# A change to a kernel

A Trainium2 kernel in Tile. Each change is traced through the code before it is run; then its result is given, and at the end why.

## The inputs

From the reference program:

~~~python
D_MODEL = 1024
BATCH = 1
SEQ = 256
DEPTH = 1
MOBA_HEADS = 8
MOBA_HEAD_DIM = 64
MOBA_WIDTH = MOBA_HEADS * MOBA_HEAD_DIM
MOBA_ROT_DIM = MOBA_HEAD_DIM // 4
MOBA_BLOCK = 256
MOBA_TOPK = 3
MOBA_Q_CHUNK = 128
MLA_HEADS = 8
MLA_NOPE = 64
MLA_ROPE = 32
MLA_V = 64
MLA_Q_LORA = 384
MLA_KV_LORA = 256
MLA_WIDTH = MLA_HEADS * MLA_V
MLA_Q_BLOCK = 128
ROPE_THETA = 500000.0
D_FF = 4 * D_MODEL
EPS = 1e-6
IN_WIDTH = 3 * MOBA_WIDTH + MLA_Q_LORA + MLA_KV_LORA + MLA_ROPE + 2 * D_MODEL
D_MIX = D_MODEL
D_A = D_MIX // 2
D_B = D_MIX - D_A
A_GROUPS = 8
A_GROUP_DIM = D_A // A_GROUPS
CHUNK = 128
B_HEADS = 8
HEAD_DIM = D_B // B_HEADS
DILATED_BRANCHES = ((128, 1), (512, 4), (2048, 16))
ROPE_THETA_2 = 10000.0
D_IN = 2 * D_A + 3 * D_B
N_KEYS = 128
N_EXPERTS = N_KEYS * N_KEYS
PEER_HEADS = 8
PEER_TOPK = 16
D_KEY = 256
PEER_TOKEN_BLOCK = 128
_drawn_inputs = setup_inputs
def setup_inputs(seed=0):
    out = dict(first_inputs(seed))
    for name, value in second_inputs(seed + 1).items():
        if name != "x":
            out[name + "_2"] = value
    return out
def setup_inputs(seed=0):
    import zlib
    import numpy as np
    out = dict(_drawn_inputs(seed))
    spreads = {}
    factors = {'b_gate': 8.0,
     'norm1_g_2': 3.334,
     'ln_v_g_2': 18.437,
     'ln_v_b_2': 17.411,
     'b_spatial_2': 18.636,
     'out_norm_a_g_2': 20.526,
     'out_norm_b_g_2': 18.256,
     'norm2_g_2': 14.881,
     'final_norm_g_2': 8.361}
    for name, (base, spread) in spreads.items():
        noise = np.random.default_rng([zlib.crc32(name.encode()), seed]).standard_normal(out[name].shape)
        drawn = base * np.exp(spread * noise) if base else spread * noise
        out[name] = __import__('jax').numpy.asarray(drawn.astype(out[name].dtype))
    for name, factor in factors.items():
        out[name] = (out[name] * factor).astype(out[name].dtype)
    return out
~~~

## The kernel

This version passes the check below. Parts that the changes do not touch are left out, as marked.

~~~python
from contextlib import ExitStack
import numpy as np
import concourse.bass as bass
import concourse.tile as tile
from concourse import mybir
from concourse._compat import with_exitstack
F32 = mybir.dt.float32
F32R = mybir.dt.float32r
I32 = mybir.dt.int32
U32 = mybir.dt.uint32
AF = mybir.ActivationFunctionType
OP = mybir.AluOpType
AX = mybir.AxisListType
PSUM = bass.MemoryType.PSUM
DRAM = bass.MemoryType.DRAM
P = 128
S = 256
TB = 2
D = 1024
KB = 8
EPS = 1e-6
NEG = -1.0e30
LOW = -3.0e38
NE = 16384
# ... lines 25 to 31 stand in the diff
C_R2 = C_DIL + 512
C_FREQ = C_R2 + 128
C_I50 = C_FREQ + 24
C_TOK = C_I50 + 50
C_N = C_TOK + 2
STAIR = [(0, 0, 1, 16), (16, 1, 1, 8), (24, 2, 1, 5), (29, 3, 1, 4), (33, 4, 1, 3), (36, 5, 3, 2), (42, 8, 8, 1)]
NCAND = 50
W1_BLOCKS = [(1536, 384), (1920, 288), (0, 512), (512, 512), (1024, 512)]
def constants():
    c = np.zeros((P, C_N), np.float32)
    q = np.arange(P)[:, None]
    k = np.arange(P)[None, :]
    c[:, C_CAUS + 128:C_CAUS + 256] = np.where(k <= q, 0.0, NEG)
    for tb in range(TB):
        i = tb * P + np.arange(P)[:, None]
        j = np.arange(S)[None, :]
        n = (np.abs(i - j) <= 64).astype(np.float64) + ((i - j) % 4 == 0) + ((i - j) % 16 == 0)
        c[:, C_DIL + tb * S:C_DIL + (tb + 1) * S] = np.where(n > 0, 8.0 * np.log(np.maximum(n, 1.0)), NEG)
    inv = np.float32(1.0) / (np.float32(10000.0) ** (np.arange(0, 64, 2, dtype=np.float32) / np.float32(64)))
    for tb in range(TB):
# ... lines 52 to 57 left out
    c[:, C_I50:C_I50 + NCAND] = np.arange(NCAND)
    c[:, C_TOK] = np.arange(P)
    c[:, C_TOK + 1] = P + np.arange(P)
    return c
@with_exitstack
def block_kernel(ctx: ExitStack, tc: tile.TileContext, a, out, dbg=None):
    nc = tc.nc
    vec, act, pe, pool = nc.vector, nc.scalar, nc.tensor, nc.gpsimd
    const = ctx.enter_context(tc.tile_pool(name="const", bufs=1))
    ring = ctx.enter_context(tc.tile_pool(name="ring", bufs=1))
    small = ctx.enter_context(tc.tile_pool(name="small", bufs=4))
    hp = ctx.enter_context(tc.tile_pool(name="hp", bufs=1))
    ps = ctx.enter_context(tc.tile_pool(name="ps", bufs=1, space=PSUM))
    dram = ctx.enter_context(tc.tile_pool(name="dram", bufs=1, space=DRAM))
    xres = dram.tile([P, TB, D], F32, name="xres")
    gd = dram.tile([NE * S, 1], F32, name="gd")
    def dump(name, t):
# ... lines 75 to 96 stand in the diff
        return got
# ... lines 98 to 104 stand in the diff
        if line[0]:
# ... lines 106 to 111 stand in the diff
        matmul(p, xl, yh, False, last)
    def split(p, h, l):
        act.activation(h, p, AF.Copy)
        vec.tensor_tensor(l, p, h.bitcast(F32), op=OP.subtract)
    def acc(shape):
        return ps.tile(shape, F32, name="acc", bufs=4)
    def mid(shape):
        return ps.tile(shape, F32, name="mid", bufs=2)
    def tps(shape):
        return ps.tile(shape, F32, name="tps", bufs=2)
    def rsqrt(s0, s1=0.0):
        x, x2, y, t, z = (small.tile([P, 1], F32, name=f"rs_{n}") for n in ("x", "x2", "y", "t", "z"))
        c = 0.375 * 0.375
        vec.tensor_scalar(x, s0, EPS, s1, op0=OP.add, op1=OP.add)
        vec.tensor_scalar(y.bitcast(I32), x.bitcast(I32), -0.5, float(0x5F3759DF), op0=OP.mult, op1=OP.add)
        vec.tensor_scalar(t, y, x, y, op0=OP.mult, op1=OP.mult)
        vec.tensor_scalar(t, t, -10.0 / 3.0, t, op0=OP.add, op1=OP.mult)
        vec.tensor_scalar(y, t, 5.0, y, op0=OP.add, op1=OP.mult)
        vec.tensor_scalar(x2, x, c, None, op0=OP.mult)
        vec.tensor_scalar(t, y, x2, y, op0=OP.mult, op1=OP.mult)
        vec.tensor_scalar(z, y, c, None, op0=OP.mult)
        vec.tensor_scalar(t, t, -10.0 / 3.0, t, op0=OP.add, op1=OP.mult)
        vec.tensor_scalar(z, t, 5.0, z, op0=OP.add, op1=OP.mult)
        return z
    def rstd(srcs, junk, n):
        s = small.tile([P, 2], F32, name="ssq")
        for i, src in enumerate(srcs):
            act.activation(junk[:, i * 512:i * 512 + src.shape[1]], src, AF.Square, scale=float(n) ** -0.5,
                           accum_out=s[:, i:i + 1])
        return rsqrt(s[:, 0:1], s[:, 1:2] if len(srcs) > 1 else 0.0)
    def parts(pl=hp):
        return (pl.tile([P, TB, KB, P], F32R, name="hh"), pl.tile([P, TB, KB, P], F32R, name="hl"))
    def gain_row(pl, name, n, tag="gain"):
        g = pl.tile([P, n], F32, name=tag, bufs=2 if tag == "gain" else 1)
        ap = a[name]
        act.dma_start(out=g[:, :n], in_=bass.AP(tensor=ap.tensor, offset=ap.offset, ap=[[0, P], [1, n]]))
        return g[:, :n]
    def transpose_split(src, nk, dsth, dstl):
        for k0 in range(0, nk, 4):
# ... lines 151 to 167 stand in the diff
            vec.scalar_tensor_tensor(y[:, c], pp[b], r, gain[:, c], op0=OP.mult, op1=OP.mult)
            vec.tensor_tensor(x[:, c], x[:, c], y[:, c], op=OP.add)
    def project(xh, xl, nk, blocks):
        for _ in projecting(xh, xl, nk, blocks):
            pass
    def projecting(xh, xl, nk, blocks, step=1):
        got = []
        for name, u0, units, w, emit in blocks:
            ws = []
            for n, pieces in enumerate(units):
                for (h, l), c in zip(weights(name, u0 + n, pieces), pieces):
                    ws += [(h[:, j:j + w], l[:, j:j + w]) for j in range(0, c, w)]
            got.append((ws, w, emit))
        for tb in range(TB):
            for ws, w, emit in got:
                p = acc([P, 512])
# ... lines 184 to 189 stand in the diff
    def rows_product(xh, xl, name, done):
        ws = [w for u in range(4) for w in weights(name, u)]
        for tb in range(TB):
            pp = [acc([P, 512]) for b in range(2)]
            for k in range(KB):
# ... lines 195 to 200 stand in the diff
            pass
    def stations(name, u, xh, xl, tile_, done):
        w = weights(name, u)
        p = tile_([P, 2, S])
        for n in range(2):
            for k in range(KB):
# ... lines 207 to 212 stand in the diff
    def rope(dst, src, cos, sin, nh, half, wk):
        c = cos.unsqueeze(1).to_broadcast([P, nh, half])
        s = sin.unsqueeze(1).to_broadcast([P, nh, half])
        x1, x2 = src[:, :, :half], src[:, :, half:]
        for d, y1, y2, op in ((dst[:, :, :half], x1, x2, OP.subtract), (dst[:, :, half:], x2, x1, OP.add)):
            t = wk.tile([P, 2, 8, 32], F32, name="rope_t", bufs=2)
            ta, tb_ = t[:, 0, :nh, :half], t[:, 1, :nh, :half]
            vec.tensor_tensor(ta, y1, c, op=OP.mult)
            vec.tensor_tensor(tb_, y2, s, op=OP.mult)
            vec.tensor_tensor(d, ta, tb_, op=op)
    def attention(wk, heads, masks, causal, filler):
        keys = [P if causal and tb == 0 else S for tb in range(TB)]
        cols = [slice(tb * keys[0], tb * keys[0] + keys[tb]) for tb in range(TB)]
        blocks = [(0, 0), (0, 1), (1, 1)] if causal else [(0, 0), (0, 1), (1, 0), (1, 1)]
        sm, po = {}, {}
        def scores_(i):
            q, k, v, scale, done = heads[i]
            p = mid([P, 512])
            s = sm[i] = wk.tile([P, 512], F32, name="at_s", bufs=3)
            m = small.tile([P, TB], F32, name="at_m")
            r = small.tile([P, TB], F32, name="at_r")
            for tb in range(TB):
                matmul(p[:, cols[tb]], q[:, tb, :], k[:, :keys[tb] // P, :], True, True)
            for tb in range(TB):
                vec.tensor_tensor_reduce(s[:, cols[tb]], p[:, cols[tb]], masks[tb], 1.0, LOW, op0=OP.add, op1=OP.max,
                                         accum_out=m[:, tb:tb + 1])
            vec.tensor_scalar(m, m, -scale, None, op0=OP.mult)
            for tb in range(TB):
                act.activation(s[:, cols[tb]], s[:, cols[tb]], AF.Exp, bias=m[:, tb:tb + 1], scale=scale,
                               accum_out=r[:, tb:tb + 1])
            vec.reciprocal(r, r)
            for tb in range(TB):
                vec.tensor_scalar(s[:, cols[tb]], s[:, cols[tb]], r[:, tb:tb + 1], None, op0=OP.mult)
        def turned(i):
            s = sm[i]
# ... lines 248 to 254 stand in the diff
            q, k, v, scale, done = heads[i]
            if i % 2 == 0:
                po[0] = acc([P, S])
            o, st = po[0][64 * (i % 2):64 * (i % 2) + 64], sm.pop(i)
            matmul(o, v(0), st[:, 0:2, :], True, False)
            if causal:
                matmul(o[:, P:], v(1), st[:, 2, :], False, True)
            else:
# ... lines 263 to 269 stand in the diff
            next(filler, None)
            turned(i)
            if i + 2 < len(heads):
# ... lines 273 to 288 stand in the diff
        c = float(np.sqrt(2.0 / np.pi))
        y = wk.tile([P, 512], F32, name="at_s", bufs=3)
        x = wk.tile([P, 4, P], F32, name="at_t", bufs=2).rearrange("p a b -> p (a b)")
        act.activation(y, p, AF.Square)
        act.activation(x, p, AF.Copy)
        vec.tensor_scalar(y, y, 0.044715, 1.0, op0=OP.mult, op1=OP.add)
        vec.tensor_tensor(y, y, x, op=OP.mult)
        act.activation(y, y, AF.Tanh, scale=c)
        vec.tensor_scalar(y, y, 0.5, 0.5, op0=OP.mult, op1=OP.add)
        vec.tensor_tensor(dst, y, x, op=OP.mult)
    p1 = ExitStack()
    xp = p1.enter_context(tc.tile_pool(name="xp", bufs=1))
    x = [xp.tile([P, D], F32, name=f"x{tb}") for tb in range(TB)]
    nc.sync.dma_start(out=x[0], in_=a["x"][0])
    g_pre = gain_row(xp, "g_pre_mix", D)
    ident = const.tile([P, P], F32, name="ident")
    act.dma_start(out=ident, in_=a["ident"])
    nc.sync.dma_start(out=x[1], in_=a["x"][1])
    b1 = ExitStack()
    wk = b1.enter_context(tc.tile_pool(name="wk1", bufs=1))
    b1b = ExitStack()
# ... lines 310 to 316 stand in the diff
    act.dma_start(out=tok, in_=a["consts"][:, C_I50:])
    post = const.tile([P, TB], I32, name="post")
    act.dma_start(out=post, in_=a["positions"])
    bgate = const.tile([P, 16], F32, name="bgate")
    act.dma_start(out=bgate, in_=a["b_gate"])
    gq = gain_row(wk, "g_q_norm", 384, tag="gq")
    gkv = gain_row(wk, "g_kv_norm", 256, tag="gkv")
    cqh = wkb.tile([P, TB, 4, P], F32R, name="oah")
    cql = wkb.tile([P, TB, 4, P], F32R, name="oal")
    ckh = wkb.tile([P, TB, 4, P], F32R, name="obh")
    ckl = wkb.tile([P, TB, 4, P], F32R, name="obl")
    krr = [wk.tile([P, 1, 32], F32, name=f"krr{tb}") for tb in range(TB)]
    qaT = wk.tile([P, TB, 4, P], F32, name="qaT")
    kaT = wk.tile([P, TB, 4, P], F32, name="kaT")
    va = wk.tile([P, TB, 512], F32, name="va")
    qbT = wk.tile([P, TB, 8, P], F32, name="qbT")
    kbT = wk.tile([P, TB, 8, P], F32, name="kbT")
    vb = wk.tile([P, TB, 512], F32, name="vb")
    def cnat(p):
        c = wk.tile([P, 512], F32, name="cnat", bufs=2)
        if p is not None:
            act.activation(c[:, :p.shape[1]], p, AF.Copy)
# ... lines 339 to 349 stand in the diff
            rope(c.rearrange("p (h d) -> p h d", h=8)[:, :, :16], p.rearrange("p (h d) -> p h d", h=8)[:, :, :16],
                 rcos[:, tb, 0:8], rsin[:, tb, 0:8], 8, 8, wk)
            heads_T(c, 4, P, dst[:, tb])
        return emit
    def emit_va(tb, p):
        act.activation(va[:, tb, :], p, AF.Copy)
    def emit_uq(b):
        def emit(tb, p):
            c = cnat(p)
            rope(c[:, :384].rearrange("p (h d) -> p h d", h=4)[:, :, 64:],
                 p.rearrange("p (h d) -> p h d", h=4)[:, :, 64:], rcos[:, tb, 8:24], rsin[:, tb, 8:24], 4, 16, wk)
            heads_T(c[:, :384], 4, 96, qbT[:, tb, 4 * b:4 * b + 4, :])
        return emit
    def emit_ukv(b):
        def emit(tb, p):
            pv = p.rearrange("p (h d) -> p h d", h=4)
            c = cnat(None)
            cv = c[:, :384].rearrange("p (h d) -> p h d", h=4)
            act.activation(cv[:, :, :64], pv[:, :, :64], AF.Copy)
# ... lines 369 to 372 left out
    whole = [(1024, 1024)] * 2
    project(hh, hl, KB, [(f"w_in_n{W1_BLOCKS[0][0]}", 0, [(768, 768)] * 2, 384, emit_cq)])
# ... lines 375 to 382 left out
    for tb in range(TB):
        vec.tensor_scalar(ang[:, tb, :], cst[:, C_FREQ:C_FREQ + 24], posf[:, tb:tb + 1], None, op0=OP.mult)
    vec.tensor_scalar(trn, ang, float(1.0 / (2.0 * np.pi)), 12582912.0, op0=OP.mult, op1=OP.add)
    vec.tensor_scalar(trn, trn, -12582912.0, None, op0=OP.add)
    rest = 2.0 * np.pi
    for bits in (8, 9, 9, 24):
# ... lines 389 to 391 left out
        vec.scalar_tensor_tensor(ang, trn, -c, ang, op0=OP.mult, op1=OP.add)
# ... lines 393 to 395 left out
    act.activation(rcos, ang, AF.Sin, scale=-1.0, bias=hpi)
    vec.tensor_scalar(bgate, bgate, 0.5, None, op0=OP.mult)
    project(hh, hl, KB, [(f"w_in_n{W1_BLOCKS[1][0]}", 0, [(576, 576)] * 2, 288, emit_ckv)])
    for b, emit in ((2, emit_rot(qaT)), (3, emit_rot(kaT)), (4, emit_va)):
        project(hh, hl, KB, [(f"w_in_n{W1_BLOCKS[b][0]}", 0, whole, 512, emit)])
    for b in range(2):
        project(ckh, ckl, 2, [("w_ukv", b, [(1024,)], 512, emit_ukv(b))])
        project(cqh, cql, 3, [("w_uq", b, [(768, 384)], 384, emit_uq(b))])
# ... lines 404 to 406 left out
    obl = wkb.tile([P, TB, 4, P], F32R, name="obl")
    caus = [cst[:, C_CAUS + 128:C_CAUS + 256], cst[:, C_CAUS:C_CAUS + 256]]
    gates = wkb.tile([P, 16, S], F32, name="gates")
    def out_parts(oh, ol):
        def done(n, p):
            split(p.rearrange("p (b t) -> p b t", b=TB), oh[:, :, n, :], ol[:, :, n, :])
        return done
    def gate_done(u, p):
        for n in range(2):
            act.activation(gates[:, 2 * u + n, :], p[:, n, :], AF.Tanh, scale=0.5, bias=bgate[:, 2 * u + n:2 * u + n + 1])
    def gating():
        for u in range(8):
            yield from stations("w_gate", u, hh, hl, acc, gate_done)
    def whole_head(t):
        return lambda h: t[:96, :, h, :]
    attention(wk, [head(pair(qaT), pair(kaT), va, h, 0.125, out_parts(oah, oal)) for h in range(8)]
              + [head(whole_head(qbT), whole_head(kbT), vb, h, 96.0 ** -0.5, out_parts(obh, obl)) for h in range(8)],
# ... lines 424 to 430 stand in the diff
        for n in range(2):
            n8 = 2 * u + n
            pp = [mid([P, S]), mid([P, S])]
            for p, oh, ol, base in ((pp[0], oah, oal, 0), (pp[1], obh, obl, 4)):
                for k in range(4):
                    h, l = (w[:, (base + k) * P:(base + k + 1) * P] for w in ws[n])
                    mm3(p, h, l, oh[:, :, k, :], ol[:, :, k, :], k == 0, k == 3)
            ma = wkb.tile([P, S], F32, name="ma", bufs=2)
            mb = wkb.tile([P, S], F32, name="mb", bufs=2)
            vec.scalar_tensor_tensor(ma, gates[:, n8, :], 1.0, pp[0], op0=OP.add, op1=OP.mult)
            vec.scalar_tensor_tensor(mb, gates[:, 8 + n8, :], 1.0, pp[1], op0=OP.add, op1=OP.mult)
            vec.tensor_tensor(ma, ma, mb, op=OP.add)
            mv = ma.rearrange("p (b t) -> p b t", b=TB)
            act.activation(mh[:, :, n8, :], mv, AF.Copy, scale=0.5)
            vec.scalar_tensor_tensor(ml[:, :, n8, :], mv, 0.5, mh[:, :, n8, :].bitcast(F32), op0=OP.mult, op1=OP.subtract)
    b1b.close()
    b1b = ExitStack()
    wk = b1b.enter_context(tc.tile_pool(name="wkm", bufs=1, side="right", reuse_waits="tile"))
    hh, hl = parts(wk)
    gpm = gain_row(wk, "g_post_mix", D)
# ... lines 451 to 459 stand in the diff
    NZ = 32
    gz = gd.rearrange("(n p f) o -> n p (f o)", p=P, n=NZ)
    zero = wk.tile([P, NE * S // (P * NZ)], F32, name="zero")
    vec.memset(zero, 0.0)
    def zeros(n0, n1):
        for n in range(n0, n1):
            after(last_raw[0], nc.sync.dma_start(out=gz[n], in_=zero))
    mf = {}
    def up_done(u, p):
        r = wk.tile([P, 2, S], F32, name="mr", bufs=2)
        act.activation(r, p, AF.Relu)
        vec.tensor_tensor(r, r, r, op=OP.mult)
        mf[u] = (wk.tile([P, 2, S], F32R, name="mfh", bufs=5), wk.tile([P, 2, S], F32R, name="mfl", bufs=5))
        split(r, *mf[u])
    def down(us, pp, done=None):
        ws = {u: weights("w_down", u) for u in us}
        for tt in ([[0], [1]] if len(us) > 1 else [[0, 1]]):
            for u in us:
                for n in range(2):
                    for tb in tt:
                        t = slice(tb * P, (tb + 1) * P)
                        for b in range(2):
# ... lines 482 to 493 stand in the diff
            t = slice(tb * P, (tb + 1) * P)
# ... lines 495 to 505 stand in the diff
    LAST = 4
    for u in range(16):
        if u >= 3 and u + 1 < 16:
            station("w_up", u - 3, hh, hl, mid, lambda v, p: up_done(v + 4, p))
        zeros(2 * u, 2 * u + 2)
        if pp is None:
            pp = [[acc([P, 512]) for b in range(2)] for tb in range(TB)]
        if u < 16 - LAST:
# ... lines 514 to 520 stand in the diff
    wk = b2.enter_context(tc.tile_pool(name="wk2", bufs=1, side="right", reuse_waits="tile"))
    qT = wk.tile([P, TB, 4, P], F32, name="qT")
    kT = wk.tile([P, TB, 4, P], F32, name="kT")
    vd = wk.tile([P, TB, 512], F32, name="vd")
    ua = wk.tile([P, TB, 512], F32, name="ua")
    vn = wk.tile([P, TB, 512], F32, name="vn")
    wsp = wk.tile([P, 8, P], F32, name="wsp")
    act.dma_start(out=wsp, in_=a["w_spatial"])
    bsp = const.tile([P, 8], F32, name="bsp")
    act.dma_start(out=bsp, in_=a["b_spatial"])
    skey = const.tile([P, 2, P], F32, name="skey")
    act.dma_start(out=skey, in_=a["sub_keys"])
    lng = gain_row(wk, "ln_v_g", 512, tag="lng")
    lnb = gain_row(wk, "ln_v_b", 512, tag="lnb")
    ong = gain_row(wk, "out_norm_g", 512, tag="ong")
    ong_t = wk.tile([P, 4], F32, name="ong_t")
    act.dma_start(out=ong_t, in_=a["out_norm_gt"])
    ones2 = wk.tile([P, 2], F32, name="ones2")
    vec.memset(ones2, 1.0)
    gn2 = gain_row(xp, "norm2_g", D)
    def emit_rot2(dst):
        def emit(tb, p):
# ... lines 543 to 546 left out
            heads_T(c, 4, P, dst[:, tb])
        return emit
    def emit_vd(tb, p):
        act.activation(vd[:, tb, :], p, AF.Copy)
    def emit_ua(tb, p):
        gelu(ua[:, tb, :], p, wk)
    def emit_v(tb, p):
# ... lines 554 to 559 left out
        r = rsqrt(mv[:, 1:2])
        vec.tensor_scalar(c, c, mv[:, 0:1], r, op0=OP.subtract, op1=OP.mult)
        vec.tensor_tensor(c, c, lng, op=OP.mult)
        vec.tensor_tensor(vn[:, tb, :], c, lnb, op=OP.add)
    mxh, mxl = parts(wk)
    xnh, xnl = parts()
    project(hh, hl, KB, [("w_in_2", 4, whole, 512, emit_rot2(qT)), ("w_in_2", 6, whole, 512, emit_rot2(kT))])
    project(hh, hl, KB, [("w_in_2", 8, whole, 512, emit_vd)])
    ssq = wk.tile([P, 2, TB], F32, name="mix_ssq")
    sq = wk.tile([P, 4, S], F32, name="mix_sq")
    def dilated(n, p):
        act.activation(sq[:, n, :], p, AF.Square)
        pv = p.rearrange("p (b t) -> p b t", b=TB)
        h, l = mxh[:, :, 4 + n, :], mxl[:, :, 4 + n, :]
        act.activation(h, pv, AF.Copy, scale=ong_t[:, n:n + 1])
        vec.scalar_tensor_tensor(l, pv, ong_t[:, n:n + 1], h.bitcast(F32), op0=OP.mult, op1=OP.subtract)
    def gated():
        for u, emit in ((2, emit_v), (0, emit_ua)):
# ... lines 578 to 622 stand in the diff
    HG = 2
    turns = [None]
    def turn_of(i):
        if turns[0] is not None:
            after(turns[0], i)
    def best16(vals, idx, src, n, first=False):
        w = pq.tile([P, P], F32, name="tk_w", bufs=2)
        i = vec.max(vals[:, 0:8], src)
        if first:
            turn_of(i)
        vec.max_index(idx[:, 0:8], vals[:, 0:8], src)
# ... lines 634 to 644 stand in the diff
    def rank(h, tb):
        if (h // HG, tb) not in halves:
            halves[h // HG, tb] = (pq.tile([P, HG, 2, 16], F32, name=f"hv{h // HG}{tb}"),
                                   pq.tile([P, HG, 2, 16], U32, name=f"hi{h // HG}{tb}"))
        hv, hi = halves[h // HG, tb]
        s = ranked.pop((h, tb))
# ... lines 651 to 673 stand in the diff
        turn_of(vec.tensor_scalar(hf[:, :, 0, :], hi[:, :, 0, :], 128.0, None, op0=OP.mult))
        turn_of(vec.tensor_copy(hf[:, :, 1, :], hi[:, :, 1, :]))
        cand = pq.tile([P, HG, NCAND], F32, name="cand")
        ecand = pq.tile([P, HG, NCAND], F32, name="ecand")
        for dst, src in ((cand, hv), (ecand, hf)):
            for o, i0, r, c in STAIR:
                turn_of(vec.tensor_tensor(dst[:, :, o:o + r * c].rearrange("p h (r c) -> p h r c", c=c),
                                          src[:, :, 0, i0:i0 + r].unsqueeze(3).to_broadcast([P, HG, r, c]),
                                          src[:, :, 1, 0:c].unsqueeze(2).to_broadcast([P, HG, r, c]), op=OP.add))
            yield
        sc = pq.tile([P, HG, 16], F32, name="sc16")
        pos = pq.tile([P, HG, 16], U32, name="pos")
        posf = pq.tile([P, HG, 16], F32, name="posf")
        ef = pq.tile([P, HG, 16], F32, name="ef")
        i50 = tok[:, :NCAND]
        for h in range(HG):
            best16(sc[:, h, :], pos[:, h, :], cand[:, h, :], NCAND)
            yield
        vec.tensor_copy(posf, pos)
        for h in range(HG):
            for k in range(16):
                junk = pq.tile([P, NCAND], F32, name="ejunk", bufs=3)
                vec.scalar_tensor_tensor(junk, i50, posf[:, h, k:k + 1], ecand[:, h, :], op0=OP.is_equal,
                                         op1=OP.mult, accum_out=ef[:, h, k:k + 1])
                if k % 8 == 7:
                    yield
        lin = pq.tile([P, HG, 16], U32, name="lin", bufs=8)
        turns[0] = vec.tensor_scalar(lin, ef, float(S), tok[:, NCAND + tb:NCAND + tb + 1], op0=OP.mult, op1=OP.add)
        gw = pq.tile([P, HG, 16], F32, name="gw", bufs=8)
        vec.tensor_tensor(gw, sc, sc[:, :, 0:1].to_broadcast([P, HG, 16]), op=OP.subtract)
        act.activation(gw, gw, AF.Exp)
        gs = pq.tile([P, HG], F32, name="gs")
        vec.tensor_reduce(gs, gw, axis=AX.X, op=OP.add)
        vec.reciprocal(gs, gs)
        vec.tensor_tensor(gw, gw, gs.unsqueeze(2).to_broadcast([P, HG, 16]), op=OP.mult)
        halves[g, tb] = (lin, gw)
        yield
    waiting = [[]]
    def scatter(h, tb):
        if waiting:
            waiting[0].append((h, tb))
            return
        lin, gw = halves[h // HG, tb]
        for k in range(16):
            d = pool.indirect_dma_start(
                out=gd, out_offset=bass.IndirectOffsetOnAxis(ap=lin[:, h % HG, k:k + 1], axis=0),
                in_=gw[:, h % HG, k:k + 1], in_offset=None, compute_op=OP.add)
            for other, o in scattered:
                if other == (h, tb) or other[1] != tb:
                    tc.declare_no_dep(d.ins, o.ins, reason="other rows of the table")
            after(pool_split[0], d)
            scattered.append(((h, tb), d))
# ... lines 726 to 734 stand in the diff
                if tb:
                    scatter(g * HG + 1, 0)
                    scatter(g * HG + 1, 1)
                for h, t in list(ranked)[:2]:
                    rank(h, t)
# ... lines 740 to 759 stand in the diff
        act.activation(acts[u], p, AF.Gelu_apprx_tanh)
    def u_unit(u):
        station("expert_u", u, xnh, xnl, mid, u_done)
    NU = NCHUNK // 2
    for u in range(NACT):
        u_unit(u)
        for _ in range(2):
            next(later, None)
    for _ in later:
        pass
    pqs.close()
    pv = ctx.enter_context(tc.tile_pool(name="pv", bufs=1, reuse_waits="tile"))
    gtab = {}
    po = [[acc([P, 512]) for b in range(2)] for tb in range(TB)]
    def v_units(us, done=None):
        ws, wt = {}, {}
        for u in us:
# ... lines 777 to 780 left out
            w = acts.pop(u)
            d = vec.tensor_tensor(w, w, gtab[u // 2][:, 2 * (u % 2):2 * (u % 2) + 2, :], op=OP.mult)
            after(last_split[0], d)
            wt[u] = (pv.tile([P, 2, S], F32R, name="ah", bufs=2), pv.tile([P, 2, S], F32R, name="al", bufs=2))
            split(w, *wt[u])
            ws[u] = weights("expert_v", u)
        for tt in ([[0], [1]] if len(us) > 1 else [[0, 1]]):
            for u in us:
                for n in range(2):
                    for tb in tt:
                        t = slice(tb * P, (tb + 1) * P)
                        for b in range(2):
                            c = slice(b * 512, (b + 1) * 512)
                            mm3(po[tb][b], wt[u][0][:, n, t], wt[u][1][:, n, t], ws[u][n][0][:, c], ws[u][n][1][:, c],
                                u + n == 0, u == NU - 1 and n == 1)
            if done:
                done(tt[0])
    fin = []
    def finish(tb):
        if not fin:
            y = hp.tile([P, TB, D], F32, name="hh")
            z = hp.tile([P, TB, D], F32, name="hl")
            pool.dma_start(out=y, in_=xres)
            ap = a["final_norm_g"]
            pool.dma_start(out=z[:, 1, :], in_=bass.AP(tensor=ap.tensor, offset=ap.offset, ap=[[0, P], [1, D]]))
            fin.extend([y, z])
        y, z, gfin = fin[0][:, tb, :], fin[1][:, 0, :], fin[1][:, 1, :]
        for b in range(2):
            c = slice(b * 512, (b + 1) * 512)
            vec.tensor_tensor(y[:, c], y[:, c], po[tb][b], op=OP.add)
        r = rstd([y[:, :512], y[:, 512:]], z, D)
        for b in range(2):
            c = slice(b * 512, (b + 1) * 512)
# ... lines 814 to 820 left out
def _cols(w, blocks, group):
# ... lines 822 to 824 left out
    for n0, n in blocks:
        for g in range(0, k, group):
            us.append(r[g:g + group, :, n0:n0 + n].transpose(1, 0, 2).reshape(P, group * n))
# ... lines 828 to 834 left out
def layout(i):
    i = {k: np.asarray(v) for k, v in i.items()}
    a = {"consts": constants(), "ident": np.eye(P, dtype=np.float32)}
    a["x"] = i["x"].reshape(TB, P, D)
# ... lines 839 to 861 left out
    a["w_out_2"] = _rows(i["w_out_2"][0])
    a["w_query_n"] = _cols(i["w_query_2"][0], [(0, 512), (512, 512)], 4)
    a["w_query"] = _station(i["w_query_2"][0][:, 1024:])
    u = i["expert_u_2"][0].reshape(NCHUNK // 2, 2, P, KB, P)
# ... lines 866 to 868 left out
def kernel(**inputs):
# ... lines 870 to 876 left out
    out = nc.dram_tensor("out_0_dram", (S, D), F32, kind="ExternalOutput").ap()
# ... lines 878 to 880 left out
    return r.results[0]["out_0_dram"].reshape(1, S, D)
~~~

## The check

Each version is built for the chip and then run in the instruction-level simulator with its race detector on. The run must end, and the outputs must be finite and agree with the reference within bounds. A version can fail by a data race, a semaphore race, a deadlock, NaN or inf, wrong values, a read of memory that it has not written, or a refusal by the build. The simulator fills memory that was never written with NaN and refuses most reads of bytes that still belong to an earlier tile. Tile gives a tile its slot at its first write; tiles of one tag take their slots in the order in which the code first writes them, while other ready work may be reordered; a deadlock over slots is found when the kernel is built. The race detector takes semaphore waits and drains, with what follows from them, as order. Queue order serves between TensorE's matmuls and transposes, except in the row-tile case below; on another engine it does not order a compute instruction's write after an earlier compute instruction's read, whatever the distance. It also counts as data races, when nothing orders them, two engines on one PSUM bank and 32-partition quadrant, reads included; two matmuls from different row tiles of one tiling mode into one bank and quadrant; and two Pool instructions in which different Q7 cores both read or both write the same 16 partitions, the cores being counted from each operand's start partition. A wait on an engine's compute instruction covers its earlier compute instructions. Most reads of SBUF or PSUM bytes last written under another tensor's name are refused, padding included.

## Change 1, to the kernel above

~~~diff
--- before.py
+++ after.py
@@ -25,7 +25,7 @@
 NCHUNK = NE // P
 NACT = 52
 NSC = 8
-QSTEPS = (11, 13, 6)
+QSTEPS = (13, 6)
 UCOLS = 2048
 C_CAUS = 0
 C_DIL = C_CAUS + 256
@@ -75,22 +75,21 @@
         if dbg and name in dbg:
             for tb in range(TB):
                 act.dma_start(out=dbg[name][:, tb, :], in_=t[tb])
-    extra, last_raw, last_split = [], [None], [None]
-    turn = [0, 0]
+    cycle, last_raw, last_split = [ring], [None], [None]
+    count = [0, 0]
     helpers = [[vec, vec, pool]]
     def weights(name, u, pieces=(1024, 1024)):
         raw = ring.tile([P, UCOLS], F32, name="raw", bufs=3)
         last_raw[0] = nc.sync.dma_start(out=raw[:, :sum(pieces)], in_=a[name][u])
-        turn[0] += 1
-        pl = (extra + [ring])[turn[0] % (1 + len(extra))]
+        count[0] += 1
+        pl = cycle[count[0] % len(cycle)]
         got, c0 = [], 0
         for n in pieces:
-            b = 2 if extra[1:] and pl is extra[1] else 4
-            h = pl.tile([P, 1024], F32R, name="wh", bufs=b)
-            l = pl.tile([P, 1024], F32R, name="wl", bufs=b)
+            h = pl.tile([P, 1024], F32R, name="wh", bufs=2 * cycle.count(pl) if len(cycle) > 1 else 4)
+            l = pl.tile([P, 1024], F32R, name="wl", bufs=2 * cycle.count(pl) if len(cycle) > 1 else 4)
             act.activation(h[:, :n], raw[:, c0:c0 + n], AF.Copy)
-            turn[1] += 1
-            eng = helpers[0][turn[1] % len(helpers[0])]
+            count[1] += 1
+            eng = helpers[0][count[1] % len(helpers[0])]
             last_split[0] = eng.tensor_tensor(l[:, :n], raw[:, c0:c0 + n], h[:, :n].bitcast(F32), op=OP.subtract)
             got.append((h, l))
             c0 += n
@@ -98,7 +97,8 @@
     def after(first, second):
         tc.add_manual_dep(second.ins, first.ins.name, mybir.DependencyInfo(
             mybir.DependencyClass.NoSync, mybir.DependencyReason.DATA), reason="issue order")
-    line = [False, None]
+    line = [True, None]
+    late = []
     def matmul(p, x, y, start, stop):
         in_line(pe.matmul(p, x, y, start=start, stop=stop))
     def in_line(i):
@@ -106,6 +106,20 @@
             if line[1] is not None:
                 after(line[1], i)
             line[1] = i
+    def turn(out, src):
+        in_line(pe.transpose(out, src, ident))
+    def defer(n, f):
+        late.append([n, f])
+    def tick(n=1):
+        for e in late:
+            e[0] -= n
+        due = [e for e in late if e[0] <= 0]
+        late[:] = [e for e in late if e[0] > 0]
+        for e in reversed(due):
+            e[1]()
+    def settle():
+        while late:
+            tick(100)
     def mm3(p, xh, xl, yh, yl, first, last):
         matmul(p, xh, yh, first, False)
         matmul(p, xh, yl, False, False)
@@ -151,17 +165,17 @@
             n = min(4, nk - k0)
             p = tps([P, 4, P])
             for k in range(n):
-                pe.transpose(p[:, k, :], src[:, (k0 + k) * P:(k0 + k + 1) * P], ident)
+                turn(p[:, k, :], src[:, (k0 + k) * P:(k0 + k + 1) * P])
             split(p[:, :n, :], dsth[:, k0:k0 + n, :], dstl[:, k0:k0 + n, :])
-    def norm_parts(wk, src, n, gain, dsth, dstl):
-        y = wk.tile([P, D], F32, name="ny", bufs=2)
+    def norm_parts(wk, src, n, gain, dsth, dstl, wait):
+        y = xp.tile([P, D], F32, name="ny", bufs=2)
         r = rstd([src[:, c:min(c + 512, n)] for c in range(0, n, 512)], y, n)
         for c in range(0, n, 512):
             e = min(c + 512, n)
             vec.scalar_tensor_tensor(y[:, c:e], src[:, c:e], r, gain[:, c:e], op0=OP.mult, op1=OP.mult)
-            transpose_split(y[:, c:e], (e - c) // P, dsth[:, c // P:e // P, :], dstl[:, c // P:e // P, :])
+        defer(wait, lambda: transpose_split(y[:, :n], n // P, dsth, dstl))
     def residual(wk, x, pp, gain):
-        y = wk.tile([P, D], F32, name="ny", bufs=2)
+        y = xp.tile([P, D], F32, name="ny", bufs=2)
         r = rstd(pp, y, D)
         for b in range(2):
             c = slice(b * 512, (b + 1) * 512)
@@ -184,6 +198,7 @@
                 for k in range(nk):
                     mm3(p[:, :w], xh[:, tb, k, :], xl[:, tb, k, :], *ws[k], k == 0, k == nk - 1)
                     if k == nk - 1:
+                        tick()
                         emit(tb, p[:, :w])
                     if k % step == step - 1:
                         yield
@@ -195,6 +210,7 @@
                 for b in range(2):
                     c = slice(b * 512, (b + 1) * 512)
                     mm3(pp[b], xh[:, tb, k, :], xl[:, tb, k, :], ws[k][0][:, c], ws[k][1][:, c], k == 0, k == KB - 1)
+            tick()
             done(tb, pp)
     def station(*args):
         for _ in stations(*args):
@@ -207,6 +223,7 @@
                 h, l = (y[:, k * P:(k + 1) * P] for y in w[n])
                 mm3(p[:, n, :], h, l, xh[:, :, k, :], xl[:, :, k, :], k == 0, k == KB - 1)
                 if n == 1 and k == KB - 1:
+                    tick()
                     done(u, p)
                 if k % 4 == 3:
                     yield
@@ -248,7 +265,7 @@
             t = tps([P, 4, P])
             for n, (kt, tb) in enumerate(blocks):
                 c = cols[tb].start + kt * P
-                in_line(pe.transpose(t[:, n, :], s[:, c:c + P], ident))
+                turn(t[:, n, :], s[:, c:c + P])
             sm[i] = wk.tile([P, 4, P], F32, name="at_t", bufs=2)
             act.activation(sm[i][:, :len(blocks), :], t[:, :len(blocks), :], AF.Copy)
         def values(i):
@@ -263,7 +280,7 @@
                 matmul(o, v(1), st[:, 2:4, :], False, True)
             if i % 2:
                 done(po[0])
-        line[:] = [True, None]
+        settle()
         scores_(0)
         scores_(1)
         for i in range(len(heads)):
@@ -273,16 +290,17 @@
                 scores_(i + 2)
             next(filler, None)
             values(i)
-        line[0] = False
         for _ in filler:
             pass
     def head(qT, kT, v, h, scale, done):
         return (qT(h), kT(h), lambda kt: v[:, kt, h * 64:(h + 1) * 64], scale, lambda p: done(h // 2, p))
     def heads_T(src, nblk, width, dst):
-        p = tps([P, 4, P])
-        for b in range(nblk):
-            pe.transpose(p[:width, b, :], src[:, b * width:(b + 1) * width], ident)
-        act.activation(dst[:width], p[:width, :nblk, :], AF.Copy)
+        def f():
+            p = tps([P, 4, P])
+            for b in range(nblk):
+                turn(p[:width, b, :], src[:, b * width:(b + 1) * width])
+            act.activation(dst[:width], p[:width, :nblk, :], AF.Copy)
+        defer(1, f)
     def pair(t):
         return lambda h: t[64 * (h % 2):64 * (h % 2) + 64, :, h // 2, :]
     def gelu(dst, p, wk):
@@ -310,7 +328,8 @@
     wkb = b1b.enter_context(tc.tile_pool(name="wk1b", bufs=1, side="right"))
     hh, hl = parts()
     for tb in range(TB):
-        norm_parts(wk, x[tb], D, g_pre, hh[:, tb], hl[:, tb])
+        norm_parts(wk, x[tb], D, g_pre, hh[:, tb], hl[:, tb], 1 + tb)
+    tick()
     cst = xp.tile([P, C_I50], F32, name="cst")
     act.dma_start(out=cst, in_=a["consts"][:, :C_I50])
     tok = const.tile([P, C_N - C_I50], F32, name="tok")
@@ -339,11 +358,11 @@
         return c
     def emit_cq(tb, p):
         c = cnat(p)
-        norm_parts(wk, c[:, :384], 384, gq, cqh[:, tb], cql[:, tb])
+        norm_parts(wk, c[:, :384], 384, gq, cqh[:, tb], cql[:, tb], 2)
     def emit_ckv(tb, p):
         c = cnat(p)
         rope(krr[tb], c[:, 256:288].rearrange("p (h d) -> p h d", h=1), rcos[:, tb, 8:24], rsin[:, tb, 8:24], 1, 16, wk)
-        norm_parts(wk, c[:, :256], 256, gkv, ckh[:, tb], ckl[:, tb])
+        norm_parts(wk, c[:, :256], 256, gkv, ckh[:, tb], ckl[:, tb], 2)
     def emit_rot(dst):
         def emit(tb, p):
             c = cnat(p)
@@ -424,7 +443,8 @@
               caus, True, gating())
     b1.close()
     b1 = ExitStack()
-    extra.append(b1.enter_context(tc.tile_pool(name="wkx", bufs=1, reuse_waits="tile")))
+    wkx = b1.enter_context(tc.tile_pool(name="wkx", bufs=1, reuse_waits="tile"))
+    cycle[:] = [ring, wkx] * 2
     mh, ml = parts()
     for u in range(4):
         ws = weights("w_branch", u)
@@ -451,9 +471,9 @@
     gpr = gain_row(wk, "g_pre_mlp", D)
     def mixed(tb, pp):
         residual(wk, x[tb], pp, gpm)
-        norm_parts(wk, x[tb], D, gpr, hh[:, tb], hl[:, tb])
+        norm_parts(wk, x[tb], D, gpr, hh[:, tb], hl[:, tb], 1 + tb)
     rows_product(mh, ml, "w_out", mixed)
-    extra.append(wk)
+    cycle[:] = [ring, wkx, ring, wkx, wk]
     dump("x1", x)
     gpo = gain_row(xp, "g_post_mlp", D)
     g_n1 = gain_row(xp, "norm1_g", D)
@@ -482,12 +502,13 @@
                             c = slice(b * 512, (b + 1) * 512)
                             mm3(pp[tb][b], mf[u][0][:, n, t], mf[u][1][:, n, t], ws[u][n][0][:, c], ws[u][n][1][:, c],
                                 u + n == 0, u == 15 and n == 1)
+            tick()
             if done:
                 done(tt[0], pp[tt[0]])
     hn, hnl = parts()
     def mlp_done(tb, pp):
         residual(wk, x[tb], pp, gpo)
-        norm_parts(wk, x[tb], D, g_n1, hn[:, tb], hnl[:, tb])
+        norm_parts(wk, x[tb], D, g_n1, hn[:, tb], hnl[:, tb], 1 + tb)
     def up_first(b):
         mf[2 * b], mf[2 * b + 1] = ([wk.tile([P, 2, S], F32R, name=n, bufs=5) for n in ("mfh", "mfl")] for _ in range(2))
         def emit(tb, p):
@@ -495,11 +516,13 @@
             r = wk.tile([P, 2, S], F32, name="mr", bufs=2).rearrange("p a b -> p (a b)")
             act.activation(r, p, AF.Relu)
             vec.tensor_tensor(r, r, r, op=OP.mult)
-            q = tps([P, 4, P])
-            for k in range(4):
-                pe.transpose(q[:, k, :], r[:, k * P:(k + 1) * P], ident)
-            for n in range(2):
-                split(q[:, 2 * n:2 * n + 2, :], mf[2 * b + n][0][:, :, t], mf[2 * b + n][1][:, :, t])
+            def f():
+                q = tps([P, 4, P])
+                for k in range(4):
+                    turn(q[:, k, :], r[:, k * P:(k + 1) * P])
+                for n in range(2):
+                    split(q[:, 2 * n:2 * n + 2, :], mf[2 * b + n][0][:, :, t], mf[2 * b + n][1][:, :, t])
+            defer(1, f)
         return emit
     project(hh, hl, KB, [("w_up_n", 2 * b, whole, 512, up_first(b)) for b in range(2)])
     pp = None
@@ -514,7 +537,7 @@
             down([u], pp)
     down(range(16 - LAST, 16), pp, mlp_done)
     dump("x2", x)
-    extra.pop()
+    cycle[:] = [ring, wkx] * 2
     b1b.close()
     hh, hl = hn, hnl
     b2 = ExitStack()
@@ -578,45 +601,45 @@
             yield from projecting(hh, hl, KB, [("w_in_2", u, whole, 512, emit)], 2)
     attention(wk, [head(pair(qT), pair(kT), vd, h, 0.125, dilated) for h in range(8)],
               [cst[:, C_DIL + tb * S:C_DIL + (tb + 1) * S] for tb in range(TB)], False, gated())
+    ws = [w for u in range(4) for w in weights("w_out_2", u)]
+    ys = []
     for tb in range(TB):
         p = acc([P, 8, 64])
         for gi in range(8):
-            pe.matmul(p[:, gi, :], wsp[:, gi, :], vn[:, tb, gi * 64:(gi + 1) * 64], start=True, stop=True)
+            matmul(p[:, gi, :], wsp[:, gi, :], vn[:, tb, gi * 64:(gi + 1) * 64], True, True)
         o = wk.tile([P, 512], F32, name="onat", bufs=2)
         vec.tensor_tensor(o.rearrange("p (g c) -> p g c", g=8), p, bsp.unsqueeze(2).to_broadcast([P, 8, 64]), op=OP.add)
         vec.tensor_tensor(o, o, ua[:, tb, :], op=OP.mult)
-        y = wk.tile([P, D], F32, name="ny", bufs=2)[:, :512]
-        act.activation(y, o, AF.Square, scale=512.0 ** -0.5, accum_out=ssq[:, 0, tb:tb + 1])
-        y = wk.tile([P, D], F32, name="ny", bufs=2)[:, :512]
-        vec.tensor_tensor(y, o, ong, op=OP.mult)
-        transpose_split(y, 4, mxh[:, tb, 0:4, :], mxl[:, tb, 0:4, :])
-    def mixer_tail():
-        p = tps([P, TB, 2])
-        for tb in range(TB):
-            for n in range(4):
-                pe.matmul(p[:, tb, :], sq[:, n, tb * P:(tb + 1) * P], ones2, start=n == 0, stop=n == 3)
-        vec.tensor_scalar(ssq[:, 1, :], p[:, :, 0], 1.0 / 512.0, None, op0=OP.mult)
-        ra = [rsqrt(ssq[:, 0, tb:tb + 1]) for tb in range(TB)]
-        rb = [rsqrt(ssq[:, 1, tb:tb + 1]) for tb in range(TB)]
-        ws = [w for u in range(4) for w in weights("w_out_2", u)]
-        for tb in range(TB):
-            for b in range(2):
-                c = slice(b * 512, (b + 1) * 512)
-                for first, r in ((4, rb), (0, ra)):
-                    p = acc([P, 512])
-                    for k in range(first, first + 4):
-                        mm3(p, mxh[:, tb, k, :], mxl[:, tb, k, :], ws[k][0][:, c], ws[k][1][:, c], k == first,
-                            k == first + 3)
-                    vec.scalar_tensor_tensor(x[tb][:, c], p, r[tb], x[tb][:, c], op0=OP.mult, op1=OP.add)
-            act.dma_start(out=xres[:, tb, :], in_=x[tb])
-            norm_parts(wk, x[tb], D, gn2, xnh[:, tb], xnl[:, tb])
-    mixer_tail()
+        y = xp.tile([P, D], F32, name="ny", bufs=2)
+        act.activation(y[:, 512:], o, AF.Square, scale=512.0 ** -0.5, accum_out=ssq[:, 0, tb:tb + 1])
+        vec.tensor_tensor(y[:, :512], o, ong, op=OP.mult)
+        ys.append(y)
+    p = tps([P, TB, 2])
+    for tb in range(TB):
+        for n in range(4):
+            matmul(p[:, tb, :], sq[:, n, tb * P:(tb + 1) * P], ones2, n == 0, n == 3)
+    vec.tensor_scalar(ssq[:, 1, :], p[:, :, 0], 1.0 / 512.0, None, op0=OP.mult)
+    rb = [rsqrt(ssq[:, 1, tb:tb + 1]) for tb in range(TB)]
+    ra = [rsqrt(ssq[:, 0, tb:tb + 1]) for tb in range(TB)]
+    def mixed_half(tb, first, r):
+        for b in range(2):
+            c = slice(b * 512, (b + 1) * 512)
+            p = acc([P, 512])
+            for k in range(first, first + 4):
+                mm3(p, mxh[:, tb, k, :], mxl[:, tb, k, :], ws[k][0][:, c], ws[k][1][:, c], k == first, k == first + 3)
+            vec.scalar_tensor_tensor(x[tb][:, c], p, r[tb], x[tb][:, c], op0=OP.mult, op1=OP.add)
+    for tb in range(TB):
+        mixed_half(tb, 4, rb)
+        transpose_split(ys[tb][:, :512], 4, mxh[:, tb, 0:4, :], mxl[:, tb, 0:4, :])
+    for tb in range(TB):
+        mixed_half(tb, 0, ra)
+        tick()
+        act.dma_start(out=xres[:, tb, :], in_=x[tb])
+        norm_parts(wk, x[tb], D, gn2, xnh[:, tb], xnl[:, tb], 1 + tb)
     dump("x3", x)
-    extra.clear()
+    cycle[:] = [ring]
     b2.close()
     b1.close()
-    p1.close()
-    pk = ctx.enter_context(tc.tile_pool(name="pk", bufs=1, reuse_waits="tile"))
     pqs = ExitStack()
     pq = pqs.enter_context(tc.tile_pool(name="pq", bufs=1, side="right", reuse_waits="tile"))
     scattered = []
@@ -634,11 +657,11 @@
         vec.match_replace(w[:, :n], vals[:, 0:8], src, LOW)
         vec.max(vals[:, 8:16], w[:, :n])
         return vec.max_index(idx[:, 8:16], vals[:, 8:16], w[:, :n])
-    halves, ranked = {}, {}
+    halves, ranked, done = {}, {}, set()
     def scores(h, tb, q):
         p = tps([P, 2, P])
         for n in range(2):
-            pe.matmul(p[:, n, :], q[:, n, :], skey[:, n, :], start=True, stop=True)
+            matmul(p[:, n, :], q[:, n, :], skey[:, n, :], True, True)
         s = pq.tile([P, 2, P], F32, name="sc", bufs=NSC)
         act.activation(s, p, AF.Copy)
         ranked[h, tb] = s
@@ -651,23 +674,24 @@
         for n in range(2):
             i = best16(hv[:, h % HG, n, :], hi[:, h % HG, n, :], s[:, n, :], P, True)
         turns[0] = i
+        done.add((h, tb))
     def query_first(b):
         def emit(tb, p):
             y = pq.tile([P, 512], F32, name="qn", bufs=1)
             act.activation(y, p, AF.Copy)
-            t = tps([P, 4, P])
-            for k in range(4):
-                pe.transpose(t[:, k, :], y[:, k * P:(k + 1) * P], ident)
-            q = pq.tile([P, 4, P], F32, name="q", bufs=2)
-            act.activation(q, t, AF.Copy)
-            for n in range(2):
-                scores(2 * b + n, tb, q[:, 2 * n:2 * n + 2, :])
+            def f():
+                t = tps([P, 4, P])
+                for k in range(4):
+                    turn(t[:, k, :], y[:, k * P:(k + 1) * P])
+                q = pq.tile([P, 4, P], F32, name="q", bufs=2)
+                act.activation(q, t, AF.Copy)
+                defer(1, lambda: [scores(2 * b + n, tb, q[:, 2 * n:2 * n + 2, :]) for n in range(2)])
+            defer(1, f)
         return emit
     def query_done(u, p):
         q = pq.tile([P, 2, S], F32, name="q", bufs=2)
         act.activation(q, p, AF.Copy)
-        for tb in range(TB):
-            scores(u + 4, tb, q[:, :, tb * P:(tb + 1) * P])
+        defer(1, lambda: [scores(u + 4, tb, q[:, :, tb * P:(tb + 1) * P]) for tb in range(TB)])
     def pairs(g, tb):
         hv, hi = halves[g, tb]
         hf = pq.tile([P, HG, 2, 16], F32, name="hf")
@@ -726,9 +750,11 @@
     def routing():
         for g in range(4):
             for tb in range(TB):
-                for h in range(HG):
-                    if (g * HG + h, tb) in ranked:
-                        rank(g * HG + h, tb)
+                for h in range(g * HG, (g + 1) * HG):
+                    while h < 8 and (h, tb) not in ranked and (h, tb) not in done:
+                        yield
+                    if (h, tb) in ranked:
+                        rank(h, tb)
                         yield
                 yield from pairs(g, tb)
                 scatter(g * HG, tb)
@@ -740,20 +766,20 @@
                     yield
     helpers[0] = [pool]
     later = routing()
-    project(xnh, xnl, KB, [("w_query_n", 0, whole, 512, query_first(0))])
+    project(xnh, xnl, KB, [("w_query_n", 2 * b, whole, 512, query_first(b)) for b in range(2)])
     for _ in range(QSTEPS[0]):
-        next(later)
-    project(xnh, xnl, KB, [("w_query_n", 2, whole, 512, query_first(1))])
-    for _ in range(QSTEPS[1]):
         next(later)
     for u in range(4):
         station("w_query", u, xnh, xnl, mid, query_done)
-        for _ in range(QSTEPS[2]):
+        for _ in range(QSTEPS[1]):
             next(later)
     pool_split = last_split[:]
     for h, tb in waiting.pop():
         scatter(h, tb)
     helpers[0] = [vec]
+    settle()
+    p1.close()
+    pk = ctx.enter_context(tc.tile_pool(name="pk", bufs=1, reuse_waits="tile"))
     acts = {}
     def u_done(u, p):
         acts[u] = pk.tile([P, 2, S], F32, name="acts", bufs=NACT)
~~~

### Trace

1. The diff, in order.
 - `QSTEPS` goes from three counts to `(13, 6)`.
 - `extra`/`turn` become `cycle`/`count`. The pool for tags `wh`/`wl` is `cycle[count[0] % len(cycle)]`, with bufs `2 * cycle.count(pl)`, or 4 when the cycle holds one pool.
 - `line = [True, None]` from the start, so every PE instruction is chained. New `late`, `turn`, `defer`, `tick` and `settle`.
 - `norm_parts`/`residual`: `ny` moves to `xp` (bufs 2), and the transposes are deferred.
 - `projecting`, `rows_product`, `stations` and `down` call `tick()`.
 - `heads_T`, `up_first`, `query_first` and `query_done` defer their PE work. `attention` calls `settle()`.
 - `cycle` is set to `[ring, wkx] * 2`, then five entries with `wk`, then `[ring, wkx] * 2`, then `[ring]`.
 - The mixer tail is rewritten with `ys`, `mixed_half` and `ra`/`rb`.
 - `p1.close()` and pool `pk` move after the query phase. `done` set; `routing` yields while a head is unranked.
 - The two `w_query_n` projections become one call with two blocks.

2. Names. `turn` is now a function, and its old list uses are all renamed `count`. `turns` and `turn_of` are separate. The set `done` is added to in `rank` and read in `routing`; functions with a parameter or local `done` shadow it harmlessly. `f` in `query_first` captures `b`, `tb`, `y` per call, so no late binding over a loop. Closed.

3. Does every deferred transpose precede its reader in the code? Start: waits 1 and 2, then `tick()` fires tb 0 and leaves tb 1 at 1. The `emit_cq` project ticks at the end of tb 0, before the tb 1 matmuls read `hh[:, 1]`. `mixed`: tb 0 has wait 1 and is fired by the tick of tb 1; tb 1 has wait 2, and the `w_up_n` project has two blocks, so two ticks come before its tb 1 matmuls. `mlp_done` followed by the `w_in_2` project (two blocks) has the same counts. `norm_parts(..., gn2, ..., 1 + tb)` is followed by the two-block query project: two ticks at tb 0, then tb 1 reads `xnh[:, 1]`. All are written first.

4. `up_first`: the last deferred piece is tb 1, b 1, that is `mf[2]` and `mf[3]`. It fires at the tick ending `down([0])`, which reads only `mf[0]`. `down([2])` comes later. `mf[0]` and `mf[1]` for tb 1 fire at the tick before the last emit. Closed.

5. `ny` has 2 slots and its transposes are deferred. Can a third `ny` be needed before the first is released? In `mixed`, tb 0: `residual` takes one and is finished with it, then `norm_parts` takes another. At tb 1 the tick fires the tb 0 transposes before `done`. The old tile's last reader is therefore earlier in the code than the new writer. In the mixer tail, `ys` holds two tiles whose transposes come in the first `mixed_half` loop, before the `norm_parts` tiles. Closed.

6. Weight slots up to the tail. A live set must fit its pools. `w_out`: four units of two pieces are 8 `wh`; cycle `[ring, wkx] * 2` gives two units to each pool, 4 tiles each, and bufs is 2 × 2 = 4. Fits. `w_up_n`: two blocks of two units, four consecutive entries of `[ring, wkx, ring, wkx, wk]`, so at most 4, 4 and 2 tiles. Fits. The last `down` with four units fits likewise. `w_in_2` with two blocks: four units over `[ring, wkx] * 2`, 4 tiles each. Fits. `w_out_2`: the same count. Closed.

7. Space: `ny` is 2 × 4096 bytes moved from the `wk` pools to `xp`, which is live beside them; no growth there. In the query phase `xp` stays (x 8 KiB, gains 8 KiB, `cst` 920 × 4 bytes, `ny` 8 KiB, about 28 KiB), while `pk`, whose `acts` alone is 52 × 2 KiB = 104 KiB, is now opened only after `p1.close()`. The printed part of that phase is smaller than before. `pq` is on the right side, so closing `p1` on the left is in order. Closed.

8. The query project. `cycle[:] = [ring]` has been executed, and `b1.close()` has closed `wkx`. So `pl` is always `ring` with `bufs` 4 for `wh` and 4 for `wl`. The call is `project(xnh, xnl, KB, [("w_query_n", 2 * b, whole, 512, query_first(b)) for b in range(2)])`, with `whole = [(1024, 1024)] * 2`.

9. Its loop by hand. For block 0, `weights("w_query_n", 0)` and `weights("w_query_n", 1)` write `wh` tiles 1 to 4. For block 1, units 2 and 3 ask for tiles 5 to 8. `_cols(..., [(0, 512), (512, 512)], 4)` confirms two units per 512-column block, each 4 × 512 = 2048 columns wide. Both blocks are gathered into `got` before any matmul. Then `for tb in range(TB): for ws, w, emit in got`:
 - tb 0, block 0 reads tiles 1 to 4;
 - tb 0, block 1 reads tiles 5 to 8;
 - tb 1, block 0 reads tiles 1 to 4 again;
 - tb 1, block 1 reads tiles 5 to 8.

10. Question: can tile 5 get a slot in time? Its first write, `act.activation(h[:, :n], raw...)`, needs one of tiles 1 to 4 released. A release depends on all accessors, and the last accessor of tile 1 is the tb 1, block 0 matmul. Could that matmul go ahead of tb 0, block 1? `in_line` adds `after(line[1], i)` from each PE instruction to the next, `line[0]` is now True throughout, and the diff removes `line[0] = False`. So tb 1, block 0 is ordered behind tb 0, block 1, whose first matmul reads tile 5. Tile 5 waits for tile 1, tile 1 waits for tb 1, block 0, and that waits for tile 5: a cycle.

11. Could spare slots break it? Only `ring` is in the cycle and `len(cycle)` is 1, so the `else 4` branch is taken: 4 slots against 8 live tiles, and `wl` likewise. `raw` has 3 slots, but it is only the source. The previous code made two calls of one block each, 4 live tiles apiece, which fits exactly. The same two-block form was safe for `w_in_2` only because `wkx` was still in the cycle. The cycle holds on every schedule.

12. Remaining places, briefly. `scores` keeps at most 8 `sc` tiles for four heads by two tb, equal to `NSC`; later ones need `rank`, which the 13 steps begin. `routing` yields in its waiting loop rather than raising. The mixer's PE work is in code order and `transpose_split` writes `mxh[:, tb, 0:4]` before `mixed_half(tb, 0, ra)` reads it. Nothing certain shows there.

13. Weighing: the slot cycle in the `w_query_n` projection is certain, and it is found as the build places tiles, before any simulated value or race could be seen. No printed hunk shows an earlier build refusal. The expected result is a deadlock over the `wh`/`wl` slots of `ring`.

Verdict before the run: it deadlocks (chance of passing: 3 in 100).

### Result

The version deadlocked.

~~~text
DeadlockException: Deadlock detected!
Tile wh_5165 (needed by I-5167, InstActivation from kernel.py::90) is waiting for a slot of tag 'wh' (without tag= or offset=, a tile's tag is its name) of pool 'ring' (bufs=4); all of that tag's slots are held by wh_5145, wh_5149, wh_5155, wh_5159.
Tile hl_13958 (needed by I-13960, InstDMACopy from kernel.py::831) is waiting for a slot of tag 'hl' (without tag= or offset=, a tile's tag is its name) of pool 'hp' (bufs=1); all of that tag's slots are held by hl_4103.
Tile hh_13957 (needed by I-13959, InstDMACopy from kernel.py::829) is waiting for a slot of tag 'hh' (without tag= or offset=, a tile's tag is its name) of pool 'hp' (bufs=1); all of that tag's slots are held by hh_4102.
Tile raw_5646 (needed by I-5647, InstDMACopy from kernel.py::83) is waiting for a slot of tag 'raw' (without tag= or offset=, a tile's tag is its name) of pool 'ring' (bufs=3); all of that tag's slots are held by raw_5163, raw_5173, raw_5507.
If the tiles on a line above must be live at the same time, raise bufs= for their tag or give some of them another tag.
  line 904, in kernel: with tile.TileContext(nc, schedule_with_timeline_sim=True) as tc:
~~~

## Trying a fix

Steps 9 to 11 already found this. The message's wh_5165, wanted by `ring` with bufs=4, is the first piece of the third `w_query_n` unit; wh_5145, wh_5149, wh_5155 and wh_5159 are the first block's four. Keeping `wkx` in `cycle` supplies the missing slots without splitting the call.

~~~diff
--- before.py
+++ after.py
@@ -638,7 +638,5 @@
         norm_parts(wk, x[tb], D, gn2, xnh[:, tb], xnl[:, tb], 1 + tb)
     dump("x3", x)
-    cycle[:] = [ring]
     b2.close()
-    b1.close()
     pqs = ExitStack()
     pq = pqs.enter_context(tc.tile_pool(name="pq", bufs=1, side="right", reuse_waits="tile"))
@@ -779,4 +777,6 @@
     helpers[0] = [vec]
     settle()
+    cycle[:] = [ring]
+    b1.close()
     p1.close()
     pk = ctx.enter_context(tc.tile_pool(name="pk", bufs=1, reuse_waits="tile"))
~~~

Four units now alternate between `ring` and `wkx`: two units, four `wh` and four `wl` tiles in each pool, against bufs 4. The two-block call and its tick counts stay. `wkx` keeps 32 KiB through the query phase, but `pk` with its 104 KiB opens only after both closes, so space should hold. Left-side pools still close in order. By count `sc` stays within eight. A race or space fault that the deadlock hid is the main risk. Chance of passing: 76 in 100.

The patched version passed the check.

The run confirms that the two-block call fits once `wkx` stays in `cycle`, and that no fault hidden behind the deadlock shows in the check; the patched version was not run on a chip. The patch cures the fault for the check and adds no ordering edge. It gives up nothing of the deferral, only 32 KiB that `wkx` holds through the query phase. The printed code shows no other place to mend.

## Why change 1 failed

The deciding rule is Tile's: a tile's slot is free only after the tile's last access, and tiles of one tag are first written in code order. Before the change each `w_query_n` block had its own `project` call, so every matmul that read its four `wh` tiles came before the next block's weights in the code, and four slots were enough.

On a chip. The build stops while the instructions are being ordered, so no program exists and nothing reaches a chip.

The trace in hindsight. The forecast of a deadlock was right, and by the true cause; steps 8 to 11 decided it. The result settles the slot cycle. The patched version, which keeps the deferred transposes and the `ny` move, also bears out steps 3 to 5 and 12 as far as the check goes. The space reasoning of step 7 used only printed tiles; the patched version keeps `wkx` open longer and still builds.

To carry over. When two weight blocks are merged into one loop that gathers all weights before its first matmul, count the tiles live across every pass against the slots of the pools active at that point, and check whether an earlier line has already reduced those pools.
